# A change to a kernel

A Trainium2 kernel in raw Bass. Each change is traced through the code before it is run; then its result is given, and at the end why.

## The inputs

From the reference program:

~~~python
D_MODEL = 1024
BATCH = 1
SEQ = 256
DEPTH = 1
GRID_W = 64
CTX_LEN = 256
N_MIXERS = 4
N_MOD = 6
EPS = 1e-6
FFN_HIDDEN = -(-8 * D_MODEL // (3 * 256)) * 256
GLA_HEADS = 4
GLA_QK = D_MODEL // 2
GLA_VD = D_MODEL
GLA_DK = GLA_QK // GLA_HEADS
GLA_DV = GLA_VD // GLA_HEADS
GLA_RANK = 16
GLA_GATE_NORM = 16.0
GLA_CHUNK = 64
GLA_IN = 2 * GLA_QK + GLA_VD + D_MODEL + 2 * GLA_RANK
HY_SHORT = 3
HY_BANDS = 16
HY_EMB = 1 + 2 * HY_BANDS
HY_FILTER_DIM = 64
HY_DECAY_TARGET = 1e-2
HY_FAST_DECAY = 0.3
HY_SLOW_DECAY = 1.5
ML_HEADS = 4
ML_INNER = 2 * D_MODEL
ML_DH = ML_INNER // ML_HEADS
ML_BLOCK = 4
ML_NBLOCKS = ML_INNER // ML_BLOCK
ML_CONV = 3
ML_CHUNK = 64
S5_GROUP = 16
S5_GROUPS = D_MODEL // S5_GROUP
S5_STATE = 64
S5_DT_MIN = 1e-3
S5_DT_MAX = 1e-1
N_GLA = (DEPTH + 3) // N_MIXERS
N_HY = (DEPTH + 2) // N_MIXERS
N_ML = (DEPTH + 1) // N_MIXERS
N_S5 = DEPTH // N_MIXERS
CHUNK = 64
A_HEADS = 8
A_DK = 128
A_DV = 128
A_CONV = 4
A_W = A_HEADS * A_DV
B_HEADS = 16
def setup_inputs(seed=0):
    out = dict(first_inputs(seed))
    for name, value in second_inputs(seed + 1).items():
        if name != "x":
            out[name + "_2"] = value
    return out
def setup_inputs(seed=0):
    import zlib
    import numpy as np
    out = dict(_drawn_inputs(seed))
    spreads = {}
    factors = {'gla_norm_g': 5.529,
     'b_ada_2': 3.086,
     'b_gate_2': 8.0,
     'a_log_2': 5.908,
     'norm_a_2': 8.0,
     'rel_bias_2': 5.005,
     'ln1_b_2': 2.781,
     'b_conv_ffn_2': 7.932,
     'ln2_b_2': 2.849}
    for name, (base, spread) in spreads.items():
        noise = np.random.default_rng([zlib.crc32(name.encode()), seed]).standard_normal(out[name].shape)
        drawn = base * np.exp(spread * noise) if base else spread * noise
        out[name] = jnp.asarray(drawn.astype(out[name].dtype))
    for name, factor in factors.items():
        out[name] = (out[name] * factor).astype(out[name].dtype)
    return out
~~~

## The kernel

This version passes the check below. Parts that the changes do not touch are left out, as marked.

~~~python
from contextlib import ExitStack
import concourse.bass as bass
from concourse import mybir
import numpy as np
F32 = mybir.dt.float32
F32R = mybir.dt.float32r
I32 = mybir.dt.int32
ALU = mybir.AluOpType
ACT = mybir.ActivationFunctionType
AX_X = mybir.AxisListType.X
P = 128
D = 1024
KT = D // P
T = 256
CHUNK = 64
HALF = 1024
NCH = T // CHUNK
FFN = 2816
FT = FFN // P
GH, GDK, GDV = 4, 128, 256
DH, DDK = 8, 128
BH, BDH = 16, 64
REL = 320
EPS_RMS, EPS_LN = 1e-6, 1e-5
# ... lines 25 to 37 stand in the diff
    for layer, pattern, count in LAYERS:
        first[layer] = (count_of["S"], turn)
        for n in range(count):
            for kind in pattern:
                laid.append((kind, LAID[layer] + n if kind == "S" and layer in LAID else count_of[kind]))
                stream.append((kind, count_of[kind]))
                count_of[kind] += 1
        turn += {"gla_k": 2 * count, "gla_v": 2 * count, "mod_first": 0, "mods": 0, "ffn_out": 4, "ffn_out_rest": 0, "band_v": 2 * count,
                 "down": 4, "gates": count + BH // 4}.get(layer, count)
    return laid, first, stream
COLUMNS = [("c", 8), ("c_ctx", 8), ("mod_b", 48), ("norm_g", 32), ("gla_b_gate", 8), ("gla_norm_g", 2),
# ... lines 49 to 55 left out
N_SPLIT = sum(count * pattern.count("S") for _, pattern, count in LAYERS)
N_ROWS = 8
RELEASE = {"S": "parts_ready", "R": "row_product", "A": "accumulated"}
# ... lines 59 to 90 left out
def two_blocks(nc, panels, x, ctx_x, columns, c_rows, w_glr, w_gate, w_beta_a, head_rows, rel_bias, out):
    _, first, stream = plan_stream()
    place = {entry: n for n, entry in enumerate(stream)}
    with ExitStack() as ctx:
        def sb(name, shape, dt=F32, scope=ctx):
            return scope.enter_context(nc.sbuf_tensor(name, shape, dt))
        signals = {}
        def S(name):
            if name not in signals:
                signals[name] = ctx.enter_context(nc.semaphore(name))
            return signals[name]
        PB = ctx.enter_context(nc.psum_tensor("panel_banks", [P, TURNS, 512], F32))
        MB = ctx.enter_context(nc.psum_tensor("work_banks", [P, 4, 512], F32))
# ... lines 104 to 109 left out
        ones = sb("ones", [P, T])
# ... lines 111 to 125 left out
        dec = sb("g_decay", [P, 8, 4])
# ... lines 127 to 134 left out
        def col(name, i=0, n=1):
            return cols[:, COL[name] + i:COL[name] + i + n]
        with ExitStack() as scope:
            hhi = sb("act_hi", [P, 16, T], F32R, scope)
# ... lines 139 to 160 left out
        with ExitStack() as scope:
            take = arena("gla_work", WORK, scope)
            g_q = take(GH, T)
            g_k = take(GH, 2 * T)
            g_v = take(4, D)
            g_r = take(KT, T)
            g_x = take(8, 2 * T)
            g_a = take(GH, 4, T, at_=take.at[0] - 4096)
            e_at = take.at[0]
            g_q1 = take(8, T)
            g_k1 = take(8, T)
            resets = take(8 * T, at_=e_at + 2048)
            g_soft = take(8, 2 * T)
            g_k3 = take(8, T, at_=e_at + 4096)
            g_q3 = take(8, T, at_=e_at + 6144)
            s_at = take.at[0]
            g_q2 = take(2, GH, P)
            g_k2 = take(2, GH, P)
            g_o = take(GH, 2, T)
# ... lines 180 to 186 left out
            g_sq = take(GH, 2, T, at_=e_at + 2048)
            g_rs = take(GH, T, at_=e_at + 4096)
# ... lines 189 to 306 left out
        def _(pe):
# ... lines 308 to 314 left out
            def take_turn():
                t = turn[0]
                turn[0] += 1
                if t >= TURNS:
                    pe.wait_ge(S("panel_evacuated"), t - TURNS + 1)
                return t % TURNS
            def three_pass(out_, weights, moving, start, stop):
                (a_hi, a_lo), (b_hi, b_lo) = weights, moving
                for p, (a, b) in enumerate(((a_hi, b_hi), (a_hi, b_lo), (a_lo, b_hi))):
# ... lines 324 to 326 left out
            def quarter(j, h, m, b, x_unit, nf=1, ready=None):
                o = PB[:, b[m], :] if nf == 2 else PB[:, b[0], m * T:m * T + T]
                for k in range(4 * h, 4 * h + 4):
# ... lines 330 to 332 left out
                    ins = three_pass(o, tuple(w[:, w0:w0 + P] for w in parts_of(j, k)),
                                     tuple(v[:, x_unit(k):x_unit(k) + nf, :] for v in (hhi, hlo)),
# ... lines 335 to 343 left out
            def token_quarter(j, h, n, b, x_unit, tile):
                unit, t0 = tile
                for k in range(4 * h, 4 * h + 4):
                    ins = three_pass(PB[:, b, (n % 2) * 256:(n % 2) * 256 + 256],
                                     tuple(v[:, x_unit(k) + unit, t0:t0 + P] for v in (hhi, hlo)),
# ... lines 349 to 351 left out
            def token_panel(j, x_unit, tiles):
                b = [take_turn() for _ in range(len(tiles) // 2)]
                for h in range(2):
                    open_half(j, h)
                    for n, tile in enumerate(tiles):
                        ins = token_quarter(j, h, n, b[n // 2], x_unit, tile)
                    ins.then_inc(S("multiplied"), 1)
            def row_product(a):
                if a >= TURNS:
                    pe.wait_ge(S("rows_read"), a - TURNS + 1)
                for h in range(2):
                    u = 2 * place[("R", a)] + h
                    pe.wait_ge(S(f"landed{u % RAW}"), 16 * (u // RAW + 1))
                    for k in range(4):
                        ins = pe.matmul(PB[0:2, a % TURNS, 0:256], cact[:, 0:2, 4 * h + k],
# ... lines 367 to 380 left out
            for k in range(KT):
                if k % 4 == 0:
                    pe.wait_ge(S("input_squares"), k // 4 + 1)
                ins = pe.matmul(MB[:, 0, :], ones[:, 0:P], sq1[:, k, :], start=(k == 0), stop=(k == KT - 1))
# ... lines 385 to 396 left out
            pair = lambda k: 2 * k
            j = 0
            panel(j, pair, 2, "h1_lo")
            j += 1
            pe.wait_ge(S("gate_w_landed"), 32)
            pe.wait_ge(S("glr_ready"), 1)
            for i in range(8):
                if i >= 3:
                    pe.wait_ge(S("gate_biased"), i - 2)
                pe.matmul(MB[:, i % 3, :], wgp[:, i * P:i * P + P], glr, start=True, stop=True)\
                    .then_inc(S("gate_sum"), 1)
            panel(j, pair, 2)
            j += 1
# ... lines 410 to 465 stand in the diff
                    ins = pe.matmul(MB[:, bank, 0:T], ones[:, 0:P], src[:, k, :], start=(k == 0),
                                    stop=(k == KT - 1))
                if r == 3:
                    ins.then_inc(S(signal), 1)
            single = lambda k: k
            turn[0] = first["gla_out"][1]
            pe.wait_ge(S("gla_read"), 4)
            for n in range(4):
                panel(j, single, ready=None if n else "gla_lo")
                j += 1
                if n == 0:
                    pe.wait_ge(S("gla_factor"), 2)
# ... lines 478 to 487 left out
            def project_hidden(j, first_turn, name):
                turn[0] = first_turn
                banks = []
                for i in range(11):
                    for h in range(2):
# ... lines 493 to 495 left out
                        for m in range(KT):
                            if f == 0 and m % 2 == 0:
                                banks.append(take_turn())
                            ins = three_pass(PB[:, banks[m // 2], (m % 2) * T:(m % 2) * T + T],
# ... lines 500 to 509 left out
            for i in range(12):
                panel(j, single, ready=None if i else "h3_lo")
                j += 1
                if i:
                    continue
# ... lines 515 to 521 left out
            def qk_norm(part):
# ... lines 523 to 526 left out
                for b in range(4):
                    ins = pe.matmul(MB[:, b, :], ones[:, 0:P], sq3[:, part * 8 + 2 * b:part * 8 + 2 * b + 2, :],
# ... lines 529 to 557 left out
            for n, row in enumerate((2, 0, 3)):
# ... lines 559 to 563 left out
            for n, row in enumerate((2, 0)):
# ... lines 565 to 573 left out
            steps = [("A", None, s_u), ("N2", s_nt, s_n), ("N2T", s_n, s_nt), ("T2", s_n, None), ("N4", s_nt, s_n),
# ... lines 575 to 577 left out
            for t in range(2):
# ... lines 579 to 581 left out
                for h in range(DH):
                    for n, rhs in enumerate((qkv, kb)):
# ... lines 584 to 589 left out
                for p, (name, lhs, rhs) in enumerate(steps):
                    for sem, count in SOLVE_WAITS[p]:
                        pe.wait_ge(S(sem), count + t * SOLVE_COUNTS[sem])
                    bank = 2 * (p % 2)
# ... lines 594 to 655 left out
            pe.wait_ge(S("panel_evacuated"), first["gates"][1])
# ... lines 657 to 672 left out
            def band_out(h):
# ... lines 674 to 677 left out
                o = PB[r, out_bank[0], (h // 2 % 2) * T:(h // 2 % 2) * T + T]
# ... lines 679 to 719 left out
        def _(act):
            def exp_table():
                act.preload_act_table_set("natural_log_exp_and_others")
# ... lines 723 to 731 left out
            def then(ins):
                steps[0] += 1
                ins.then_inc(S("act_step"), 1)
                act.wait_ge(S("act_step"), steps[0])
            def upper_half(v):
                while done[0] <= min(v, 2 * N_SPLIT - 1):
                    v_, (j, h) = done[0], divmod(done[0], 2)
                    u = 2 * place[("S", j)] + h
                    act.wait_ge(S(f"landed{u % RAW}"), 16 * (u // RAW + 1))
                    if v_ >= PARTS:
                        act.wait_ge(S("multiplied"), v_ - PARTS + 1)
                    act.activation(whi[:, v_ % PARTS, :], raw[:, u % RAW, :], ACT.Copy)\
                        .then_inc(S("upper_ready"), 1)
                    done[0] += 1
            def upper_parts(j):
                upper_half(2 * j + 1)
            def product(j):
                upper_half(2 * j + 4)
                act.wait_ge(S("multiplied"), 2 * j + 2)
            def factor(out_, sums, n, which, name):
                then(act.activation(out_, sums, ACT.Ln, scale=1.0 / n, bias=eps[:, which:which + 1]))
                act.activation(out_, out_, ACT.Exp, scale=-0.5).then_inc(S(name), 1)
# ... lines 754 to 758 left out
            exp_table()
            act.wait_ge(S("x_landed"), 32)
            act.wait_ge(S("constants"), CONSTANTS)
            for k in (0, 4):
                act.activation(sq1[:, k:k + 4, 0:T], xt[:, k:k + 4], ACT.Square)
                act.activation(sq1[:, k:k + 4, T:2 * T], xc[:, k:k + 4], ACT.Square).then_inc(S("input_squares"), 1)
            for a in range(N_ROWS):
                if a == TURNS:
                    act.wait_ge(S("norm_sum"), 1)
                    factor(rs[:], MB[:, 0, :], D, 0, "norm_factor")
                act.wait_ge(S("row_product"), 2 * a + 2)
                act.activation(mod_rows[:, a, :], PB[0:2, a % TURNS, 0:256], ACT.Copy).then_inc(S("rows_read"), 1)
            upper_parts(0)
            def h1_upper(k):
                act.wait_ge(S("h1_ready"), k + 1)
                act.activation(hhi[:, 2 * k:2 * k + 2, :].rearrange("p a b -> p (a b)"), h1[:, k, :], ACT.Copy)\
# ... lines 775 to 783 left out
            h1_upper(KT - 1)
            widen_c(1)
            exp_table()
            upper_parts(1)
            turn = 0
            def bank():
                nonlocal turn
                turn += 1
# ... lines 792 to 814 stand in the diff
            act.activation(g_q1, g_q1, ACT.Exp, scale=1 / 16).then_inc(S("gate_exp"), 1)
# ... lines 816 to 854 stand in the diff
                    if bias is None:
                        ins = act.activation(hhi[:, base + k, :], src(k), ACT.Copy)
# ... lines 857 to 863 stand in the diff
                    f = 2 * r + m
                    ins = act.activation(y1[:, f, :], b[:, m * T:m * T + T], ACT.Identity, scale=scale[:, f:f + 1])
                ins.then_inc(S("panel_evacuated"), 1)
            act.wait_ge(S("gains_ready"), 1)
            for i in range(4):
                if i < 2:
                    product(j)
                act.wait_ge(S("multiplied"), 2 * j + 2)
                evacuate_scaled(bank(), i, gcol)
                if i < 3:
                    upper_parts(j + 2)
# ... lines 875 to 880 left out
            factor(rs[:, 0:T], MB[:, 0, 0:T], D, 0, "norm_factor")
            for r in range(4):
                act.wait_ge(S("x_new"), r + 1)
                act.activation(sq2[:, 2 * r:2 * r + 2, :], xt[:, 2 * r:2 * r + 2, :], ACT.Square)\
                    .then_inc(S("squares"), 1)
            upper_parts(j + 1)
            act.wait_ge(S("norm_sum"), 3)
            factor(rs[:, 0:T], MB[:, 0, 0:T], D, 0, "norm_factor")
            upper_tiles("h2_scaled", lambda k: h2[:, k, :], "h2_hi", bias=lambda k: modc[:, 24 + k, 0:1])
            widen_c(2)
            def hidden_upper(i, name):
                act.wait_ge(S(name), i + 1)
                act.activation(fhi[:, i, :], f_g[:, i % 2, :], ACT.Copy).then_inc(S("panel_evacuated"), 1)
            for i in range(22):
                product(j)
                act.activation(f_s[:, i % 2, :], bank()[:, 0:T], ACT.Silu).then_inc(S("hidden_silu"), 1)
                upper_parts(j + 2)
# ... lines 898 to 901 left out
            exp_table()
            for i in range(11):
                upper_parts(j + 2)
                j += 1
            act.wait_ge(S("multiplied"), 2 * j)
            banks = [bank() for _ in range(4)]
            for r in range(4):
                act.activation(sq2[:, 2 * r:2 * r + 2, :], pair(banks[r]), ACT.Square).then_inc(S("squares"), 1)
            act.wait_ge(S("gains_ready"), 2)
            for r in range(4):
# ... lines 912 to 915 left out
                ins.then_inc(S("panel_evacuated"), 1)
            act.wait_ge(S("norm_sum"), 4)
            factor(rs[:, 0:T], MB[:, 0, 0:T], D, 0, "norm_factor")
            upper_tiles("h3_ready", lambda k: h3[:, k, :], "h3_hi")
# ... lines 920 to 922 left out
            exp_table()
            then(act.activation(hm[:, 4, :], hm[:, 1, :], ACT.Abs))
            then(act.activation(hm[:, 4, :], hm[:, 4, :], ACT.Exp, scale=-1.0))
# ... lines 926 to 929 left out
            for i in range(12):
                product(j)
                b = bank()
                for m in range(2):
                    ins = act.activation(cy[:, i % 2, m, :], b[:, m * T:m * T + T], ACT.Identity,
                                         scale=col("conv_a_2", 72 + 2 * i + m))
                ins.then_inc(S("conv_begun"), 1)
                upper_parts(j + 2)
                act.wait_ge(S("conv_done"), i + 1)
                act.activation(qkv[:, 2 * i:2 * i + 2, :], cy[:, i % 2, :, :], ACT.Silu)\
                    .then_inc(S("panel_evacuated"), 1)
                j += 1
            for i in range(4):
                product(j)
                act.activation(zs[:, 2 * i:2 * i + 2, :], pair(bank()), ACT.Silu).then_inc(S("panel_evacuated"), 1)
                upper_parts(j + 2)
                if i < 2:
                    act.wait_ge(S("panel_evacuated"), first["z"][1])
                    act.activation(sq3[:, 8 * i:8 * i + 8, :], qkv[:, 8 * i:8 * i + 8, :], ACT.Square)\
# ... lines 949 to 951 left out
            def tend(step):
                while 2 * taken[0] + 2 <= tended(step):
                    g = taken[0]
                    upper_half(2 * j + g + PARTS)
                    if g % 2 and g < 24:
# ... lines 957 to 960 left out
                        act.activation(dst, pair(bank()), ACT.Copy, scale=BDH ** -0.5 if i < 4 else 1.0)\
                            .then_inc(S("panel_evacuated"), 1)
                    taken[0] += 1
            exp_table()
            all_banks = MB[:].rearrange("p a b -> p (a b)")
            act.wait_ge(S("qk_sums"), 1)
            factor(rs2, all_banks, 1, 0, "qk_factor")
# ... lines 968 to 970 left out
            factor(rs2, all_banks, 1, 0, "qk_factor")
# ... lines 972 to 988 left out
            for c in range(NCH):
# ... lines 990 to 994 left out
                act.activation(vn[rows, :], flat(MB[rows, 2:4, :]), ACT.Copy).then_inc(S("v_new"), 1)
# ... lines 996 to 998 left out
                act.activation(odq[:, :, cs], b, ACT.Square).then_inc(S("delta_squares"), 1)
                act.activation(od[:, :, cs], b, ACT.Copy).then_inc(S("panel_evacuated"), 1)
# ... lines 1001 to 1008 left out
            def evacuate_gates(i):
# ... lines 1010 to 1014 left out
                ins.then_inc(S("panel_evacuated"), 1)
# ... lines 1016 to 1021 left out
            for h in range(BH):
# ... lines 1023 to 1027 left out
                act.activation(bpt[:, h % 2, :], MB[:, 2 + h % 2, 0:384], ACT.Copy).then_inc(S("probs_turned"), 1)
# ... lines 1029 to 1032 left out
                if h % 4 == 3:
                    act.wait_ge(S("band_out"), h + 1)
                    act.activation(ob[:, 2 * g:2 * g + 2, :], pair(bank()), ACT.Copy).then_inc(S("panel_evacuated"), 1)
# ... lines 1036 to 1040 left out
            act.activation(flat(hhi[:, 8:16, :]), flat(od), ACT.Copy).then_inc(S("oa_hi"), 1)
# ... lines 1042 to 1044 left out
            act.wait_ge(S("panel_evacuated"), first["branch_a"][1])
            act.activation(ga, ga, ACT.Sigmoid).then_inc(S("gates_open"), 1)
            exp_table()
            act.activation(flat(hhi[:, 0:8, :]), flat(ob), ACT.Copy).then_inc(S("ob_hi"), 1)
# ... lines 1049 to 1052 left out
            for dst in (ya, yb):
                for i in range(4):
                    product(j)
                    act.activation(dst[:, 2 * i:2 * i + 2, :], pair(bank()), ACT.Copy)\
                        .then_inc(S("panel_evacuated"), 1)
# ... lines 1058 to 1064 left out
            for i in range(4):
# ... lines 1066 to 1071 left out
                ins.then_inc(S("panel_evacuated"), 1)
                upper_parts(j + 2)
                j += 1
            def layer_norm(count, name, dst, done_name):
                act.wait_ge(S("ln_sum"), count)
                act.activation(rs[:, 0:T], MB[:, 0, 0:T], ACT.Copy, scale=1.0 / D).then_inc(S("ln_mean"), 1)
                for r in range(4):
                    act.wait_ge(S("ln_centred"), 4 * count + r - 3)
                    act.activation(sq2[:, 2 * r:2 * r + 2, :], y3[:, 2 * r:2 * r + 2, :], ACT.Square)\
                        .then_inc(S("ln_squares"), 1)
                act.wait_ge(S("ln_var"), count)
                factor(rs[:, T:2 * T], MB[:, 1, 0:T], D, 1, "ln_factor")
                for k in range(KT):
                    act.wait_ge(S("ln_scaled"), 8 * (count - 1) + k + 1)
                    act.activation(dst[:, k, :], y3[:, k, :], ACT.Identity, bias=col(name, k))\
# ... lines 1087 to 1089 left out
            def h4_upper(k):
                act.wait_ge(S("h4_ready"), k + 1)
                act.activation(hhi[:, k, :], h2[:, k, :], ACT.Copy).then_inc(S("h4_hi"), 1)
# ... lines 1093 to 1095 left out
            for i in range(22):
                product(j)
                b = bank()
                for m in range(2):
                    ins = act.activation(f_u[:, i % 2, m, :], b[:, m * T:m * T + T], ACT.Identity,
                                         scale=col("conv_ffn_2", 88 + 22 * m + i),
                                         bias=col("b_conv_ffn_2", 22 * m + i))
                ins.then_inc(S("up_begun"), 1)
                upper_parts(j + 2)
# ... lines 1105 to 1110 left out
            exp_table()
            for i in range(11):
                upper_parts(j + 2)
                j += 1
            act.wait_ge(S("multiplied"), 2 * j)
            for r in range(4):
                b = bank()
# ... lines 1118 to 1121 left out
                ins.then_inc(S("panel_evacuated"), 1)
            layer_norm(2, "ln2_b_2", f_out, "out_ready")
        @block.vector
        def _(dve):
            done = [0]
            steps = [0]
            def then(ins):
                steps[0] += 1
                ins.then_inc(S("dve_step"), 1)
                dve.wait_ge(S("dve_step"), steps[0])
            def lower_half(v):
                while done[0] <= min(v, 2 * N_SPLIT - 1):
                    v_, (j, h) = done[0], divmod(done[0], 2)
                    u = 2 * place[("S", j)] + h
                    dve.wait_ge(S("upper_ready"), v_ + 1)
                    dve.tensor_tensor(wlo[:, v_ % PARTS, :], raw[:, u % RAW, :],
                                      whi[:, v_ % PARTS, :].bitcast(F32), ALU.subtract)\
                        .then_inc(S("parts_ready"), 1)
                    done[0] += 1
            def lower_parts(j):
                lower_half(2 * j + 1)
# ... lines 1143 to 1146 left out
            def over_tokens(v, n=T):
                return v.unsqueeze(2).to_broadcast([v.shape[0], v.shape[1], n])
            def over_tiles(v, n):
                return v.unsqueeze(1).to_broadcast([v.shape[0], n, v.shape[1]])
            fed = [0]
            def accumulate(count=1):
                for _ in range(count):
                    n = fed[0]
                    fed[0] += 1
                    if n in (0, 16):
                        dve.wait_ge(S("c_wide"), 1 + n // 16)
                    for h in range(2):
                        u = 2 * place[("A", n)] + h
                        dst = modc[:, 16 + 2 * n + h, 0:1] if n < 16 else mod2[:, 2 * n - 32 + h:2 * n - 31 + h]
                        dve.wait_ge(S(f"landed{u % RAW}"), 16 * (u // RAW + 1))
                        dve.tensor_tensor_reduce(raw[:, u % RAW, :], raw[:, u % RAW, :], cwide[:], 1.0, 0.0,
                                                 ALU.mult, ALU.add, dst).then_inc(S("accumulated"), 1)
# ... lines 1164 to 1166 left out
            lower_parts(0)
            dve.wait_ge(S("rows_turned"), 1)
            then(dve.tensor_tensor(modc[:, 0:16, :], MB[:, 1, 0:32].rearrange("p (a b) -> p a b", b=2),
                                   over_tokens(col("mod_b", 0, 16), 2), ALU.add))
            for s in range(2):
                ins = dve.scalar_tensor_tensor(sc_a[:, s, :], modc[:, 8:16, s], 1.0, col("norm_g", 0, 8),
                                               ALU.add, ALU.mult)
            then(ins)
            dve.wait_ge(S("norm_factor"), 1)
            def h1_lower(k):
                dve.wait_ge(S("h1_hi"), k + 1)
                lower(flat(hlo[:, 2 * k:2 * k + 2, :]), h1[:, k, :], flat(hhi[:, 2 * k:2 * k + 2, :]), "h1_lo")
            for k in range(KT):
                for s in range(2):
                    dve.scalar_tensor_tensor(h1[:, k, s * T:s * T + T], (xt[:], xc)[s][:, k, :],
                                             sc_a[:, s, k:k + 1], rs[:, s * T:s * T + T], ALU.mult, ALU.mult)\
                        .then_inc(S("h1_scaled"), 1)
                if k >= 2:
                    h1_lower(k - 2)
            h1_lower(6)
# ... lines 1187 to 1193 stand in the diff
                    .then_inc(S("gate_biased"), 1)
            lower_parts(2)
            dve.wait_ge(S("constants"), GLA_CONSTANTS)
            for d in range(2):
                dve.wait_ge(S("gate_soft"), d + 1)
                x4, e4 = flat(g_x[:, 4 * d:4 * d + 4, :]), flat(g_soft[:, 4 * d:4 * d + 4, :])
# ... lines 1200 to 1206 stand in the diff
                edge = lat[:, :, tile, P - 1 if d == 0 else 0]
                dve.tensor_tensor(g_q1[:, 4 * d:4 * d + 4, :].rearrange("p h (t c) -> p h t c", c=P), lat,
                                  lat[:, :, :, mid:mid + 1].to_broadcast([P, GH, 2, P]), ALU.subtract)
                of = dec[:, 4 * d:4 * d + 4, :]
                dve.tensor_copy(of[:, :, 0:2], lat[:, :, :, mid])
                dve.tensor_tensor(of[:, :, 2], lat[:, :, 1 - tile, mid], edge, ALU.subtract)
# ... lines 1213 to 1221 stand in the diff
            then(ins)
# ... lines 1223 to 1241 stand in the diff
                dve.tensor_tensor(g_q2[:, d], g_q1[:, 4 * d:4 * d + 4, qt:qt + P],
                                  of[:, :, 2:3].to_broadcast([P, GH, P]), ALU.mult)
# ... lines 1244 to 1255 stand in the diff
                diag = g_a[:, :, b, b * P:b * P + P]
# ... lines 1257 to 1276 stand in the diff
                if bias is None:
                    ins = dve.tensor_tensor(lo, src, hi, ALU.subtract)
                else:
                    ins = dve.scalar_tensor_tensor(lo, src, bias, hi, ALU.add, ALU.subtract)
                ins.then_inc(S(name + "_lo"), 1)
            def staggered(make, split, behind=2, n=KT):
                for k in range(n + behind):
                    if k < n:
                        make(k)
# ... lines 1286 to 1294 stand in the diff
                if i < 3:
                    lower_parts(j + 2)
                j += 1
            def group(v, r):
                return v[:, 2 * r:2 * r + 2, :]
            def add_normed(r):
                dve.wait_ge(S("dve_step"), steps[0])
                dve.tensor_tensor(group(xt, r), group(xt, r), group(y1, r), ALU.add).then_inc(S("x_new"), 1)
# ... lines 1303 to 1308 left out
            then(dve.scalar_tensor_tensor(sc_a[:, 0, :], modc[:, 32:40, 0], 1.0, col("norm_g", 16, 8),
                                          ALU.add, ALU.mult))
            dve.wait_ge(S("panel_evacuated"), 22)
# ... lines 1312 to 1314 left out
            lower_parts(j + 1)
            dve.wait_ge(S("x_new"), 4)
            dve.wait_ge(S("norm_factor"), 3)
            staggered(lambda k: dve.scalar_tensor_tensor(h2[:, k, :], xt[:, k, :], sc_a[:, 0, k:k + 1],
                                                         rs[:, 0:T], ALU.mult, ALU.mult)
                      .then_inc(S("h2_scaled"), 1),
                      lambda k: lower_tile(k, h2[:, k, :], "h2", bias=modc[:, 24 + k, 0:1]))
            def hidden_lower(i, evacuated, name):
                dve.wait_ge(S("panel_evacuated"), evacuated + i + 1)
                lower(flo[:, i, :], f_g[:, i % 2, :], fhi[:, i, :], name)
            t0 = first["ffn_in"][1]
            accumulate()
            for i in range(22):
                if i >= 2:
                    dve.wait_ge(S("hidden_lo"), i - 1)
                accumulate()
                lower_half(2 * j + 4)
                dve.wait_ge(S("hidden_silu"), i + 1)
                dve.tensor_tensor(f_g[:, i % 2, :], f_s[:, i % 2, :], PB[:, (t0 + i) % TURNS, T:2 * T], ALU.mult)\
                    .then_inc(S("hidden_gated"), 1)
                lower_parts(j + 2)
# ... lines 1336 to 1339 left out
            for i in range(11):
                if i < 1:
                    accumulate()
                lower_parts(j + 2)
                j += 1
                if i == 1:
                    dve.wait_ge(S("accumulated"), 80)
                    then(dve.tensor_tensor(modc[:, 40:48, 0], modc[:, 40:48, 0], col("mod_b", 40, 8), ALU.add))
                    dve.tensor_tensor(gcol[:], modc[:, 40:48, 0], col("norm_g", 24, 8), ALU.mult)\
                        .then_inc(S("gains_ready"), 1)
                    then(dve.tensor_tensor(mod2[:], mod2[:], col("b_ada_2", 0, 48), ALU.add))
                    then(dve.tensor_scalar(sc_a[:, 1, :], mod2[:, 8:16], 1.0, None, ALU.add))
            dve.wait_ge(S("panel_evacuated"), first["qkv"][1])
# ... lines 1353 to 1359 left out
            staggered(make_h3, lambda k: lower_tile(k, h3[:, k, :], "h3"), behind=1)
# ... lines 1361 to 1364 left out
            then(dve.scalar_tensor_tensor(hm[:, 6, :], hm[:, 1, :], 0.0, hm[:, 4, :], ALU.max, ALU.add))
            then(dve.tensor_scalar(hm[:, 1, :], hm[:, 6, :], hrow[:, 0:1], -1.0, ALU.mult, ALU.mult))
            for c in range(NCH):
                cs = slice(c * CHUNK, c * CHUNK + CHUNK)
                ins = dve.tensor_tensor_scan(hm[:, 2, cs], ones[0:DH, 0:CHUNK], hm[:, 1, cs], 0.0,
                                             ALU.mult, ALU.add)
            then(ins)
            rows = hm[:, 2, :].rearrange("p (c t) -> p c t", t=CHUNK)
            dve.tensor_tensor(hm[:, 5, :].rearrange("p (c t) -> p c t", t=CHUNK),
                              rows[:, :, CHUNK - 1:CHUNK].to_broadcast([DH, NCH, CHUNK]), rows, ALU.subtract)\
# ... lines 1375 to 1377 left out
            for i in range(12):
                lower_half(2 * j + 4)
                dve.wait_ge(S("conv_begun"), i + 1)
                b = PB[:, (t0 + i) % TURNS, :]
                for s in range(1, 4):
                    for m in range(2):
                        o = cy[:, i % 2, m, s:T]
                        ins = dve.scalar_tensor_tensor(o, b[:, m * T:m * T + T - s],
                                                       col("conv_a_2", 24 * (3 - s) + 2 * i + m), o,
                                                       ALU.mult, ALU.add)
                    if s < 3:
                        then(ins)
                ins.then_inc(S("conv_done"), 1)
                lower_parts(j + 2)
                j += 1
            for i in range(4):
                lower_parts(j + 2)
                j += 1
            taken = [0]
            def tend(step):
                while 2 * taken[0] + 2 <= tended(step):
                    lower_half(2 * j + taken[0] + PARTS)
# ... lines 1400 to 1462 left out
            for c in range(NCH):
# ... lines 1464 to 1484 left out
                dve.wait_ge(S("panel_evacuated"), first["band_v"][1] + 2 * c + 2)
# ... lines 1486 to 1524 left out
            def merge(i):
                dve.wait_ge(S("panel_evacuated"), first["branch_b"][1] + i + 1)
                then(dve.tensor_tensor(group(yb, i), group(yb, i), ga[:, 8 + 2 * i:10 + 2 * i, :], ALU.mult))
                dve.tensor_tensor(group(ya, i), group(ya, i), group(yb, i), ALU.add).then_inc(S("merged"), 1)
            def residual(turn, r):
                dve.wait_ge(S("panel_evacuated"), turn + r + 1)
# ... lines 1531 to 1541 left out
            dve.wait_ge(S("panel_evacuated"), first["branch_b"][1])
# ... lines 1543 to 1614 left out
def _lay_out(inputs):
# ... lines 1616 to 1627 left out
    gla, w2 = a["gla_w_in"][0], a["w_in_2"][0]
# ... lines 1629 to 1663 left out
~~~

## The check

Each version is built for the chip and then run in the instruction-level simulator with its race detector on. The run must end, and the outputs must be finite and agree with the reference within bounds. A version can fail by a data race, a semaphore race, a deadlock, NaN or inf, wrong values, a read of memory that it has not written, or a refusal by the build. The simulator fills memory that was never written with NaN and refuses most reads of bytes that still belong to an earlier tile. The race detector takes semaphore waits and drains, with what follows from them, as order. Queue order serves between TensorE's matmuls and transposes, except in the row-tile case below; on another engine it does not order a compute instruction's write after an earlier compute instruction's read, whatever the distance. It also counts as data races, when nothing orders them, two engines on one PSUM bank and 32-partition quadrant, reads included; two matmuls from different row tiles of one tiling mode into one bank and quadrant; and two Pool instructions in which different Q7 cores both read or both write the same 16 partitions, the cores being counted from each operand's start partition. A wait on an engine's compute instruction covers its earlier compute instructions. Most reads of SBUF or PSUM bytes last written under another tensor's name are refused, padding included.

## Change 1, to the kernel above

~~~diff
--- before.py
+++ after.py
@@ -25,13 +25,13 @@
 ALPHA = 2.0 ** 0.25
 NEG = -1e30
 RAW, PARTS, TURNS = 6, 4, 4
-LAYERS = [("mod_first", "R", 8), ("gla_k", "S", 2), ("gla_q", "S", 2), ("gla_r", "S", 2), ("gla_r_rest", "SA", 2),
-          ("gla_v", "SAA", 4), ("mods", "A", 2), ("gla_out", "SA", 4), ("ffn_in", "SA", 22),
+LAYERS = [("mod_first", "R", 8), ("gla_k", "S", 2), ("gla_q", "S", 2), ("gla_r", "S", 4),
+          ("gla_v", "SAA", 4), ("mods", "A", 4), ("gla_out", "SA", 4), ("ffn_in", "SA", 22),
           ("ffn_out", "SA", 2), ("ffn_out_rest", "S", 9), ("qkv", "S", 12), ("z", "S", 4),
           ("band_q", "S", 4), ("band_k", "S", 4), ("band_v", "S", 4), ("gates", "S", 8),
           ("branch_a", "S", 4), ("branch_b", "S", 4), ("mix", "S", 4), ("up", "S", 22),
           ("down", "S", 11)]
-LAID = {"gla_k": 0, "gla_v": 2, "gla_q": 6, "gla_r": 8, "gla_r_rest": 10}
+LAID = {"gla_k": 0, "gla_v": 2, "gla_q": 6, "gla_r": 8}
 def plan_stream():
     laid, first, stream, count_of = [], {}, [], {"S": 0, "R": 0, "A": 0}
     turn = 0
@@ -410,56 +410,68 @@
             for _ in range(6):
                 panel(j, pair)
                 j += 1
-            for i in range(4):
-                if i == 3:
-                    pe.wait_ge(S("gate_biased"), 8)
-                    pe.wait_ge(S("ctx_keys"), 1)
+            def ctx_scores():
+                pe.wait_ge(S("gate_biased"), 8)
+                pe.wait_ge(S("ctx_keys"), 1)
+                for h in range(GH):
+                    for t in range(2):
+                        for d in range(2):
+                            ins = pe.matmul(MB[:, h, t * T:t * T + T], g_k3[:, 4 * d + h, t * P:t * P + P],
+                                            g_q3[:, 4 * d + h, :], start=(d == 0), stop=(d == 1))
+                    ins.then_inc(S("ctx_scores"), 1)
+            def lat_scores():
+                pe.wait_ge(S("lat_keys"), 1)
+                for h in range(GH):
+                    pe.wait_ge(S("ctx_weights"), h + 1)
+                    for n, (key, query) in enumerate(((g_k1[:, h, 0:P], g_q1[:, h, 0:P]), (g_k2[:, 0, h, :], g_q2[:, 0, h, :]),
+                                                      (g_k2[:, 1, h, :], g_q2[:, 1, h, :]),
+                                                      (g_k1[:, 4 + h, P:T], g_q1[:, 4 + h, P:T]))):
+                        ins = pe.matmul(MB[:, h, n * P:n * P + P], key, query, start=True, stop=True)
+                    ins.then_inc(S("lat_scores"), 1)
+            def other_scores():
+                for b, i0, t in ((0, 4, 0), (1, 0, 1)):
+                    pe.wait_ge(S("lat_weights"), b + 1)
                     for h in range(GH):
-                        for t in range(2):
-                            for d in range(2):
-                                ins = pe.matmul(MB[:, h, t * T:t * T + T], g_k3[:, 4 * d + h, t * P:t * P + P],
-                                                g_q3[:, 4 * d + h, :], start=(d == 0), stop=(d == 1))
-                        ins.then_inc(S("ctx_scores"), 1)
-                token_panel(j, pair, [(0, 0), (0, P), (1, 0), (1, P)])
-                j += 1
-            pe.wait_ge(S("lat_keys"), 1)
-            for h in range(GH):
-                pe.wait_ge(S("ctx_weights"), h + 1)
-                for n, (key, query) in enumerate(((g_k1[:, h, 0:P], g_q1[:, h, 0:P]), (g_k2[:, 0, h, :], g_q2[:, 0, h, :]),
-                                                  (g_k2[:, 1, h, :], g_q2[:, 1, h, :]),
-                                                  (g_k1[:, 4 + h, P:T], g_q1[:, 4 + h, P:T]))):
-                    ins = pe.matmul(MB[:, h, n * P:n * P + P], key, query, start=True, stop=True)
-                ins.then_inc(S("lat_scores"), 1)
-            def values(h, tiles, last):
+                        ins = pe.matmul(MB[:, b, h * P:h * P + P], g_k1[:, i0 + h, t * P:t * P + P],
+                                        g_q1[:, i0 + h, t * P:t * P + P], start=True, stop=True)
+                    ins.then_inc(S("other_scores"), 1)
+            def values(h):
+                pe.wait_ge(S("panel_evacuated"), 12 + 2 * h)
                 for v in range(2):
-                    for n in tiles:
-                        ins = pe.matmul(PB[:, h, v * T:v * T + T], g_v[:, n, h * GDV + v * P:h * GDV + v * P + P],
+                    for n in (2, 3, 0, 1):
+                        ins = pe.matmul(MB[:, (h + 2) % 4, v * T:v * T + T],
+                                        g_v[:, n, h * GDV + v * P:h * GDV + v * P + P],
                                         g_a[:, h, n, :], start=(n == 2 and v == 0), stop=(n == 1),
                                         skip_group_check=True)
-                if last:
-                    ins.then_inc(S("gla_done"), 1)
-            pe.wait_ge(S("panel_evacuated"), 18)
-            for h in (0, 1):
-                values(h, (2, 3), False)
-            for b, i0, t in ((0, 4, 0), (1, 0, 1)):
-                pe.wait_ge(S("lat_weights"), b + 1)
-                for h in range(GH):
-                    ins = pe.matmul(MB[:, b, h * P:h * P + P], g_k1[:, i0 + h, t * P:t * P + P],
-                                    g_q1[:, i0 + h, t * P:t * P + P], start=True, stop=True)
-                ins.then_inc(S("other_scores"), 1)
-            for h in (2, 3):
-                values(h, (2, 3), False)
-            pe.wait_ge(S("lat_weights"), GH)
-            pe.wait_ge(S("weights_ready"), 2)
-            for h in range(GH):
-                values(h, (0, 1), True)
-            for h in range(GH):
+                ins.then_inc(S("gla_done"), 1)
+            def gla_norm(h):
                 pe.wait_ge(S("gla_squares"), h + 1)
                 for v in range(2):
-                    ins = pe.matmul(MB[:, 2 + h // 2, (h % 2) * T:(h % 2) * T + T], ones[:, 0:P], g_sq[:, h, v, :],
+                    ins = pe.matmul(PB[:, h // 2, (h % 2) * T:(h % 2) * T + T], ones[:, 0:P], g_sq[:, h, v, :],
                                     start=(v == 0), stop=(v == 1))
                 if h % 2:
                     ins.then_inc(S("gla_norm_sum"), 1)
+            for i in range(4):
+                if i == 0:
+                    ctx_scores()
+                elif i == 1:
+                    lat_scores()
+                elif i == 2:
+                    other_scores()
+                else:
+                    pe.wait_ge(S("lat_weights"), GH)
+                    pe.wait_ge(S("weights_ready"), 2)
+                    values(0)
+                    values(1)
+                token_panel(j, pair, [(0, 0), (0, P), (1, 0), (1, P)])
+                j += 1
+            values(2)
+            pe.wait_ge(S("panel_evacuated"), 18)
+            gla_norm(0)
+            gla_norm(1)
+            values(3)
+            gla_norm(2)
+            gla_norm(3)
             def norm_part(name, count, r, src, bank=0, signal="norm_sum"):
                 pe.wait_ge(S(name), count + r + 1)
                 for k in (2 * r, 2 * r + 1):
@@ -792,23 +804,19 @@
                 return PB[:, (turn - 1) % TURNS, :]
             def pair(b):
                 return b.rearrange("p (a b) -> p a b", a=2)
-            j = 0
-            for i in range(2):
-                product(j)
+            def evacuate_keys(i):
                 for m in range(2):
                     act.activation(g_k[:, 2 * i + m, :], bank(), ACT.Copy).then_inc(S("panel_evacuated"), 1)
-                upper_parts(j + 2)
-                j += 1
-                x4, e4 = (v[:, 4 * i:4 * i + 4, :] for v in (g_x, g_soft))
-                act.wait_ge(S("gate_biased"), 4 * i + 4)
+            product(0)
+            evacuate_keys(0)
+            upper_parts(2)
+            for d in range(2):
+                x4, e4 = (v[:, 4 * d:4 * d + 4, :] for v in (g_x, g_soft))
+                act.wait_ge(S("gate_biased"), 4 * d + 4)
                 then(act.activation(e4, x4, ACT.Abs))
                 then(act.activation(e4, e4, ACT.Exp, scale=-1.0))
                 act.activation(e4, e4, ACT.Ln, bias=eps[:, 2:3]).then_inc(S("gate_soft"), 1)
-            for i in range(2):
-                product(j)
-                act.activation(g_q[:, 2 * i:2 * i + 2, :], pair(bank()), ACT.Copy).then_inc(S("panel_evacuated"), 1)
-                upper_parts(j + 2)
-                j += 1
+            upper_half(6)
             act.wait_ge(S("cumulated"), 1)
             act.activation(g_k1, g_q1, ACT.Exp, scale=-1 / 16).then_inc(S("gate_exp"), 1)
             act.activation(dec[:], dec[:], ACT.Exp, scale=1 / 16)
@@ -816,39 +824,51 @@
             for i in range(8):
                 ins = act.activation(g_k3[:, i, :], g_x[:, i, T:2 * T], ACT.Exp, scale=-1 / 16, bias=ends[:, i:i + 1])
             ins.then_inc(S("gate_exp"), 1)
+            product(1)
+            evacuate_keys(1)
+            upper_parts(3)
+            j = 2
+            for i in range(2):
+                product(j)
+                act.activation(g_q[:, 2 * i:2 * i + 2, :], pair(bank()), ACT.Copy).then_inc(S("panel_evacuated"), 1)
+                upper_parts(j + 2)
+                j += 1
             for i in range(4):
                 product(j)
                 act.activation(g_r[:, 2 * i:2 * i + 2, :], pair(bank()), ACT.Silu).then_inc(S("panel_evacuated"), 1)
                 upper_parts(j + 2)
                 j += 1
+            def square_head(h):
+                act.wait_ge(S("gla_done"), h + 1)
+                act.activation(g_sq[:, h].rearrange("p a b -> p (a b)"), MB[:, (h + 2) % 4, :], ACT.Square)\
+                    .then_inc(S("gla_squares"), 1)
+            def gla_factor(n):
+                act.wait_ge(S("gla_norm_sum"), n + 1)
+                factor(g_rs[:, 2 * n:2 * n + 2, :].rearrange("p a b -> p (a b)"), PB[:, n, :], GDV, 0, "gla_factor")
+            for h in range(GH):
+                act.wait_ge(S("ctx_scores"), h + 1)
+                act.activation(g_a[:, h, 2:4, :], pair(MB[:, h, :]), ACT.Copy).then_inc(S("ctx_weights"), 1)
             for i in range(4):
-                if i < 3:
+                if i < 2:
                     product(j)
                 act.wait_ge(S("multiplied"), 2 * j + 2)
                 for m in range(2):
                     act.activation(g_v[:, 2 * m:2 * m + 2, i * GDV:i * GDV + GDV], pair(bank()), ACT.Copy)\
                         .then_inc(S("panel_evacuated"), 1)
-                if i == 3:
-                    continue
-                upper_parts(j + 2)
-                j += 1
+                if i < 2:
+                    upper_parts(j + 2)
+                j += 1
+                if i == 0:
+                    for h in range(GH):
+                        act.wait_ge(S("lat_scores"), h + 1)
+                        act.activation(g_a[:, h, 0:2, :], pair(MB[:, h, :]), ACT.Copy).then_inc(S("lat_weights"), 1)
                 if i == 2:
-                    for h in range(GH):
-                        act.wait_ge(S("ctx_scores"), h + 1)
-                        act.activation(g_a[:, h, 2:4, :], pair(MB[:, h, :]), ACT.Copy).then_inc(S("ctx_weights"), 1)
-            j += 1
-            exp_table()
-            for h in range(GH):
-                act.wait_ge(S("lat_scores"), h + 1)
-                act.activation(g_a[:, h, 0:2, :], pair(MB[:, h, :]), ACT.Copy).then_inc(S("lat_weights"), 1)
-            for h in range(GH):
-                act.wait_ge(S("gla_done"), h + 1)
-                act.activation(g_sq[:, h].rearrange("p a b -> p (a b)"), PB[:, h, :], ACT.Square)\
-                    .then_inc(S("gla_squares"), 1)
-            upper_parts(13)
-            for n in range(2):
-                act.wait_ge(S("gla_norm_sum"), n + 1)
-                factor(g_rs[:, 2 * n:2 * n + 2, :].rearrange("p a b -> p (a b)"), MB[:, 2 + n, :], GDV, 0, "gla_factor")
+                    exp_table()
+                    square_head(0)
+                    square_head(1)
+            square_head(2)
+            gla_factor(0)
+            upper_parts(12)
             def upper_tiles(name, src, done_name, base=0, ready=0, bias=None):
                 for k in range(KT):
                     act.wait_ge(S(name), ready + k + 1)
@@ -857,7 +877,13 @@
                     else:
                         ins = act.activation(hhi[:, base + k, :], src(k), ACT.Identity, bias=bias(k))
                     ins.then_inc(S(done_name), 1)
-            upper_tiles("gla_gated", lambda k: g_o[:, k // 2, k % 2, :], "gla_hi")
+            for k in range(KT):
+                if k == 4:
+                    square_head(3)
+                    gla_factor(1)
+                act.wait_ge(S("gla_gated"), k + 1)
+                act.activation(hhi[:, k, :], g_o[:, k // 2, k % 2, :], ACT.Copy).then_inc(S("gla_hi"), 1)
+            upper_parts(13)
             def evacuate_scaled(b, r, scale):
                 act.activation(sq2[:, 2 * r:2 * r + 2, :], pair(b), ACT.Square).then_inc(S("squares"), 1)
                 for m in range(2):
@@ -1187,7 +1213,7 @@
             h1_lower(7)
             dve.wait_ge(S("glr_sum"), 1)
             dve.tensor_copy(glr, MB[0:32, 0, :]).then_inc(S("glr_ready"), 1)
-            lower_parts(1)
+            lower_half(4)
             for i in range(8):
                 dve.wait_ge(S("gate_sum"), i + 1)
                 dve.tensor_scalar(g_x[:, i, :], MB[:, i % 3, :], col("gla_b_gate", i), None, ALU.add)\
@@ -1200,7 +1226,7 @@
                 then(dve.scalar_tensor_tensor(x4, x4, 0.0, e4, ALU.min, ALU.subtract))
                 x4 = x4 if d == 0 else x4[:, ::-1]
                 then(dve.tensor_tensor_scan(x4, resets, x4, 0.0, ALU.mult, ALU.add))
-                lower_parts(3 + d)
+            lower_half(6)
             for d in range(2):
                 lat = g_x[:, 4 * d:4 * d + 4, 0:T].rearrange("p h (t c) -> p h t c", c=P)
                 mid, tile, end = (63, 0, T - 1) if d == 0 else (64, 1, 0)
@@ -1213,9 +1239,16 @@
                 dve.tensor_tensor(of[:, :, 3], edge, lat[:, :, tile, mid], ALU.subtract)
                 ins = dve.tensor_scalar(ends[:, 4 * d:4 * d + 4], g_x[:, 4 * d:4 * d + 4, T + end], 1 / 16, None, ALU.mult)
             ins.then_inc(S("cumulated"), 1)
+            lower_parts(3)
+            dve.wait_ge(S("panel_evacuated"), 4)
+            dve.wait_ge(S("gate_exp"), 3)
+            for d in range(2):
+                k1, k3 = g_k1[:, 4 * d:4 * d + 4, :], g_k3[:, 4 * d:4 * d + 4, :]
+                dve.tensor_tensor(k3, k3, g_k[:, :, T:2 * T], ALU.mult)
+                ins = dve.tensor_tensor(k1, k1, g_k[:, :, 0:T], ALU.mult)
+            then(ins)
             lower_parts(5)
             dve.wait_ge(S("panel_evacuated"), first["gla_r"][1])
-            dve.wait_ge(S("gate_exp"), 2)
             for d in range(2):
                 q4 = g_q1[:, 4 * d:4 * d + 4, :]
                 ins = dve.scalar_tensor_tensor(flat(q4), flat(q4), GDK ** -0.5, flat(g_q), ALU.mult, ALU.mult)
@@ -1223,19 +1256,9 @@
             lower_parts(6)
             for d in range(2):
                 q4, q3 = (v[:, 4 * d:4 * d + 4, :].rearrange("p h (t c) -> p h t c", c=P) for v in (g_q1, g_q3))
-                dve.tensor_tensor(q3, q4, dec[:, 4 * d:4 * d + 4, 0:2].unsqueeze(3).to_broadcast([P, GH, 2, P]), ALU.mult)
-            dve.wait_ge(S("gate_exp"), 3)
-            for d in range(2):
-                k3 = g_k3[:, 4 * d:4 * d + 4, :]
-                ins = dve.tensor_tensor(k3, k3, g_k[:, :, T:2 * T], ALU.mult)
+                ins = dve.tensor_tensor(q3, q4, dec[:, 4 * d:4 * d + 4, 0:2].unsqueeze(3).to_broadcast([P, GH, 2, P]), ALU.mult)
             ins.then_inc(S("ctx_keys"), 1)
             lower_parts(7)
-            for d in range(2):
-                k1 = g_k1[:, 4 * d:4 * d + 4, :]
-                ins = dve.tensor_tensor(k1, k1, g_k[:, :, 0:T], ALU.mult)
-            then(ins)
-            accumulate()
-            lower_parts(8)
             for d in range(2):
                 qt, kt = (T - P, 0) if d == 0 else (0, T - P)
                 of = dec[:, 4 * d:4 * d + 4, :]
@@ -1244,12 +1267,10 @@
                 ins = dve.tensor_tensor(g_k2[:, d], g_k1[:, 4 * d:4 * d + 4, kt:kt + P],
                                         of[:, :, 3:4].to_broadcast([P, GH, P]), ALU.mult)
             ins.then_inc(S("lat_keys"), 1)
-            accumulate()
-            lower_parts(9)
-            for i in range(4):
+            lower_parts(8)
+            for i in range(3):
                 accumulate(2)
-                if i < 2:
-                    lower_parts(10 + i)
+                lower_parts(9 + i)
             dve.wait_ge(S("lat_weights"), GH)
             for b, mask in ((0, above), (1, below)):
                 dve.wait_ge(S("other_scores"), b + 1)
@@ -1257,20 +1278,20 @@
                 then(dve.copy_predicated(diag, over_tiles(mask.bitcast(I32), GH),
                                          MB[:, b, :].rearrange("p (a b) -> p a b", a=GH)))
                 dve.tensor_tensor(diag, diag, over_tiles(twice_diag[:], GH), ALU.mult).then_inc(S("weights_ready"), 1)
-            accumulate(2)
+            accumulate(3)
+            def gate_head(h):
+                dve.wait_ge(S("gla_squares"), h + 1)
+                for v in range(2):
+                    ins = dve.scalar_tensor_tensor(g_o[:, h, v, :], MB[:, (h + 2) % 4, v * T:v * T + T],
+                                                   col("gla_norm_g", v), g_r[:, 2 * h + v, :], ALU.mult, ALU.mult)
+                ins.then_inc(S("gla_read"), 1)
+            gate_head(0)
+            gate_head(1)
+            accumulate(3)
             dve.wait_ge(S("accumulated"), 24)
             then(dve.tensor_tensor(modc[:, 16:40, 0], modc[:, 16:40, 0], col("mod_b", 16, 24), ALU.add))
-            for h in range(GH):
-                dve.wait_ge(S("gla_squares"), h + 1)
-                for v in range(2):
-                    ins = dve.scalar_tensor_tensor(g_o[:, h, v, :], PB[:, h, v * T:v * T + T],
-                                                   col("gla_norm_g", v), g_r[:, 2 * h + v, :], ALU.mult, ALU.mult)
-                ins.then_inc(S("gla_read"), 1)
-            dve.wait_ge(S("gla_read"), 4)
             dve.tensor_tensor(gcol[:], modc[:, 16:24, 0], col("norm_g", 8, 8), ALU.mult)\
                 .then_inc(S("gains_ready"), 1)
-            lower_parts(13)
-            dve.wait_ge(S("gla_factor"), 2)
             def lower_tile(k, src, name, base=0, bias=None):
                 dve.wait_ge(S(name + "_hi"), k + 1)
                 hi, lo = hhi[:, base + k, :].bitcast(F32), hlo[:, base + k, :]
@@ -1286,9 +1307,17 @@
                     if k >= behind:
                         split(k - behind)
             g_ot = lambda k: g_o[:, k // 2, k % 2, :]
-            staggered(lambda k: dve.tensor_tensor(g_ot(k), g_ot(k), g_rs[:, k // 2, :], ALU.mult)
-                      .then_inc(S("gla_gated"), 1),
-                      lambda k: lower_tile(k, g_ot(k), "gla"))
+            for n in range(2):
+                gate_head(n + 2)
+                dve.wait_ge(S("gla_read"), 2 * n + 2)
+                dve.wait_ge(S("gla_factor"), n + 1)
+                for k in range(4 * n, 4 * n + 4):
+                    dve.tensor_tensor(g_ot(k), g_ot(k), g_rs[:, k // 2, :], ALU.mult).then_inc(S("gla_gated"), 1)
+                if n == 0:
+                    lower_parts(12)
+                for k in range(4 * n, 4 * n + 4):
+                    lower_tile(k, g_ot(k), "gla")
+            lower_parts(13)
             j = 12
             for i in range(4):
                 accumulate()
~~~

### Trace

1. Hunks in order.
- LAYERS/LAID: `gla_r_rest` merges into `gla_r` (4 S); two A entries move to `mods`.
- PE: score stages become functions placed before token panels 8 to 11. `values` moves from PB bank h to MB bank (h+2)%4, and the norm sums from MB 2,3 to PB 0,1.
- ACT: keys(1) evacuation moves after the gate exponentials. Score copies, head squares and factors are interleaved, and `product` is dropped for i=2 and i=3.
- ACT tail: `gla_hi` splits at k=4.
- DVE: `lower_half(4)`, `lower_half(6)`; K products come early behind `panel_evacuated` 4; accumulates are regrouped; `gate_head` reads MB; gating goes in two halves.

2. Stream and turns. S totals stay 12 before `gla_out`. Laid indices are k 0-1, q 6-7, r 8-11, v 2-5, as before. A totals 8+4=12, which was 2+8+2. Turns are 4+2+4+8=18, so `gla_out` still starts at 18 and `gla_r` at 6. Positions: S0-7 at 8-15, S8 16, A0 17, A1 18, S9 19, A2 20, A3 21, S10 22, A4 23, A5 24, S11 25, A6 26, A7 27, A8-11 28-31, S12 32, A12 33, S13 34. The loader itself is left out; by RAW=6 halves, an entry reuses the slot three positions back.

3. Does the start deadlock? DVE `lower_half(4)` needs `upper_ready` 5. ACT's `product(0)` makes half 4 after `multiplied` 1, which needs only parts 0, h1 and landed S2. PE panel 0 has these, and the gate matmuls follow it. ACT evacuates keys 0, makes half 5, and waits for `gate_biased` 4 and 8, which DVE gives directly after. DVE's `lower_parts(2)` takes half 5. ACT sends both `gate_soft`, then `upper_half(6)` needs `multiplied` 3, from panel 1 with halves 2 and 3 already lowered. DVE `lower_half(6)` and `cumulated` follow, and ACT continues. No cycle appears.

4. Early K products. `dve.wait_ge(S("panel_evacuated"), 4)` needs ACT `evacuate_keys(1)`, reached after three `gate_exp`. DVE's preceding `lower_parts(3)` wants `upper_ready` 8. ACT `upper_parts(3)` stands after keys(1), and its wait `multiplied` 4 is met by panel 1. PE panel 2 needs turn 4, hence evacuated 1, already met. `gate_exp` 3 covers k1, dec, q1 and k3. k1 aliases `resets`; ACT overwrites it only after `cumulated`, behind both scans. `then(ins)` orders k1 before the k2 products. The removed gate_exp 2 wait is subsumed by 3.

5. Middle panels. DVE waits evacuated 6, which ACT reaches at j=3. `lower_parts(6)`, `(7)`, `(8)` need ACT's work at j=4, 5, 6, each fed by a panel whose parts were lowered earlier. At j=7, `product(7)` makes half 18 of S9; its slot belonged to S8, released by `lower_parts(8)`, itself fed at j=6. This closes.

6. Token panels. PE `ctx_scores` waits `ctx_keys`. ACT copies four banks, then `product(8)` needs S10 landed. S10's slot is S9's, and the loads ahead of it need A0 and A1 accumulated. DVE does `accumulate(2)`, then `lower_parts(9)` with half 19 from j=7. At i=1, S11 needs A2, A3 and S10 released: DVE has `accumulate(2)` and `lower_parts(10)`, fed by ACT at i=0. Then A4, A5 and `lower_parts(11)` are fed at i=1. Parts for panel 11 are therefore ready without any later step.

7. Could g_a destroy g_x too early? They coincide by `at_=take.at[0] - 4096`. ACT's reads for k3 signal `gate_exp` 3, which passes through DVE `ctx_keys` and PE `ctx_scores` back to ACT. DVE's reads precede `cumulated`. The write after read is ordered by semaphores.

8. MB banks. `lat_scores` overwrites bank h after `ctx_weights` h+1. `other_scores` takes bank b after `lat_weights` b+1. values(0), values(1) use banks 2 and 3 after `lat_weights` 4; values(2), values(3) use banks 0 and 1 after `weights_ready` 2, which follows DVE's reads. ACT squares first, and DVE reads the same bank only after `gla_squares` h+1, so the two readers never meet. `start` is only on the first matmul of the bank; the v=1 half finds its bits clear and overwrites, as the PSUM page of the Trainium skill describes.

9. g_v readiness. After token panel i the evacuated count is 10+2(i+1), so `12 + 2 * h` is exactly head h: 12, 14, 16, 18. ACT at i=2 reaches 16, then waits `gla_done` 1 and 2. PE issues these before panel 11, needing only 12, 14, `lat_weights` 4 and `weights_ready` 2. DVE gets there after `lower_parts(11)`. Panel 11 takes turns 16 and 17, needing 13 and 14. No loop forms.

10. PB norm banks. Turns 16 and 17 are banks 0 and 1. PE waits evacuated 18 before `gla_norm(0)`. Is ACT's factor read safe from a later panel? Turn 18 goes to bank 2; then `pe.wait_ge(S("gla_factor"), 2)` precedes the panels that reach bank 0 at turn 20 and bank 1 at turn 21. The Exp carrying `gla_factor` follows the Ln through `then`. Closed.

11. g_sq aliases g_k1, and g_rs aliases g_k3. ACT's first square waits `gla_done` 1; matmuls complete in order (TensorE page), so other_scores and ctx_scores have finished reading. DVE's k1 reads precede `lat_keys`. Both aliases hold.

12. Tail. DVE: A6-A8, heads 0 and 1, A9-A11, making 24 increments. A8's slot is S11's, already lowered. ACT after square 2 and factor 0 makes S12; its slot was A9's, accumulated before `gate_head(2)`. DVE sends gated 1-4, lowers S12, and then four tiles on `gla_hi` 1-4, which ACT sends before `square_head(3)`. PE values(3) and the last norms depend on ACT only. `gate_head(3)` and factor 2 then proceed. S13's slot was A11's. In-place gating waits `gla_read` 2 and 4, a single in-order incrementer, so heads 0-1 and 0-3 are complete.

13. hhi is overwritten from k=0 after ACT's `multiplied` 24 wait, so panel 11 has finished reading; hlo follows `gla_hi`. The `gla_lo` total is 8. MB bank 0 is reused by `norm_part` only after PE's `gla_read` 4. ACT j becomes 8+4=12, matching DVE's and PE's. The log/exp table is requested again at i=2 after Silu, before any factor.

14. Early g_o writes. Heads 0 and 1 are written while panel 11 may still run. g_o is taken from its own stretch after g_k2; the takes on lines 180-186 are left out. The printed readers of nearby buffers end before `gla_done`. Nothing printed overlaps.

15. Weighing: no fault was found in slots, counts, aliases or banks. The riskiest new access is ACT's read of PB banks 0 and 1 for the factors against reuse by `gla_out` panels, closed by `pe.wait_ge(S("gla_factor"), 2)`. The remaining risk is in unseen arena aliases and loader lines. The forecast is a pass.

Verdict before the run: it passes the check (chance of passing: 86 in 100).

### Result

The version passed the check. It also gave the right result on a Trainium2 chip.

## Why change 1 passed

A near version failed with a data race:

~~~text
PsumBankConflict: PSUM bank conflict (core 0): Activation READ(work_banks) and the earlier DVE READ(work_banks) both use PSUM bank 6, partitions 0-31, and nothing orders them: the earlier instruction is DVE instruction #128 and engine Activation is only synchronized with DVE instructions through #114.
[cut]
~~~

From that version to this one:

~~~diff
--- before.py
+++ after.py
@@ -1281,5 +1281,5 @@
             accumulate(3)
             def gate_head(h):
-                dve.wait_ge(S("gla_done"), h + 1)
+                dve.wait_ge(S("gla_squares"), h + 1)
                 for v in range(2):
                     ins = dve.scalar_tensor_tensor(g_o[:, h, v, :], MB[:, (h + 2) % 4, v * T:v * T + T],
~~~

The most fragile point is two engines reading one work bank. `values(h)` sums head h into `MB[:, (h + 2) % 4, ...]`. `square_head(h)` then reads that bank on Activation, and `gate_head(h)` reads it on DVE. In this version only Activation starts from `gla_done`. DVE waits `dve.wait_ge(S("gla_squares"), h + 1)`, which the Square itself increments, so the two reads are in sequence.

The near version waited `gla_done` in `gate_head`. PE's increment then released both readers and left nothing between them. Its message names an Activation read and a DVE read of `work_banks` in bank 6. Taking the four banks of `PB` as 0 to 3, bank 6 is `MB` index 2, so likely head 0. The message does not print the source lines.

The deciding rule is in the check and the message: two engines on one bank and quadrant need order, even if both only read. The PSUM page says the same of the chip, with wrong data in colliding reads. The kernel before the change read these sums from `PB[:, h, ...]` and had the same `gla_squares` wait.

In the other direction, `norm_part` may reuse `MB` only after PE's wait for `gla_read` 4. The near version was not run on a chip, as far as shown.

The trace in hindsight. Step 8 decided it: "DVE reads the same bank only after `gla_squares` h+1, so the two readers never meet". That is the wait whose loss failed the near version, though step 15 ranked the `PB` factor reads as riskier.

Step 1 is false in "`product` is dropped for i=2 and i=3". The old guard `if i < 3:` already left out i=3; `if i < 2:` newly drops i=2 alone.

The slot, turn and semaphore counts of steps 2 to 13 agree with the printed code on recount. Steps 2 and 14 leaned on the unseen loader and unseen takes; the pass shows no fault there in the simulator, and the chip run gave the right result.

To carry over. When a change moves a matmul result that two engines read into another PSUM bank, check that the second reader is ordered after the first reader's read (here by a wait on that read's own increment), not merely after the matmul.
